# Two-layer trunk: modulated norm, convolution, grouped and latent attention, gated feed-forward

A Trainium2 kernel in Tile, and a series of changes to it. Each change is traced through the code, then its result is given.

The kernel unrolls two layers into a list of `Step` objects, each holding weight blocks, a function and a pump budget. `Feeder` loads blocks into `raw` tiles and splits most of them into F32R `hi` and `lo` halves, and TensorE forms the products hi·hi, hi·lo and lo·hi in PSUM tiles. `Attention.run` walks 16 heads in units, scoring one unit while `pv` handles the unit `LAG` = 4 places earlier, and a negated row maximum enters each score through an extra row that `mrow` names. Deferred work waits in `bgq` and `cvq`, and modulation matmuls are inserted as steps by `bg_step`. The code runs under `manual_schedule`, so each engine keeps the order of the code, and the framework derives semaphore waits and slot reuse from the accesses to each tile.

## The inputs

The reference program's inputs, by name, type and shape:

~~~text
x: float32 [1, 512, 1024]
c: float32 [1, 1024]
ctx: float32 [1, 256, 1024]
c_ctx: float32 [1024]
w_mod: float32 [2, 1024, 6144]
b_mod: float32 [2, 6144]
g_norm1: float32 [2, 1024]
g_norm2: float32 [2, 1024]
w_in: float32 [2, 1024, 5536]
b_gate: float32 [2, 3072]
conv_dw_w: float32 [2, 31, 512]
conv_dw_b: float32 [2, 512]
conv_ln_g: float32 [2, 512]
conv_ln_b: float32 [2, 512]
w_conv_out: float32 [2, 512, 1024]
g_q_a: float32 [2, 384]
w_q_b: float32 [2, 384, 768]
g_kv_a: float32 [2, 256]
w_kv_b: float32 [2, 256, 1024]
g_mla_q: float32 [2, 96]
g_mla_k: float32 [2, 96]
w_mla_o: float32 [2, 512, 1024]
g_gqa_q: float32 [2, 64]
g_gqa_k: float32 [2, 64]
w_gqa_o: float32 [2, 512, 1024]
w_out: float32 [2, 1024, 1024]
w_up: float32 [2, 1024, 5632]
ffn_dw_w: float32 [2, 3, 5632]
ffn_dw_b: float32 [2, 5632]
w_down: float32 [2, 2816, 1024]
~~~

## The kernel

This version passes the check below. Parts that the changes do not touch are left out, as marked.

~~~python
from collections import deque
from contextlib import ExitStack
import concourse.bass as bass
import concourse.tile as tile
from concourse import mybir
from concourse._compat import with_exitstack
F32 = mybir.dt.float32
F32R = mybir.dt.float32r
I32 = mybir.dt.int32
AF = mybir.ActivationFunctionType
ALU = mybir.AluOpType
AX = mybir.AxisListType
L, D, NX, NCTX = 2, 1024, 512, 256
T = NX + NCTX
KD = D // 128
CW, CD = 31, 512
NH = 8
QK, NOPE, ROPE = 96, 64, 32
DFF = 2816
KF = DFF // 128
GROUPS = [6, 6, 5, 5]
EPS = 1e-6
MLA_SCALE = QK ** -0.5
GQA_SCALE = NOPE ** -0.5
RAW_BUFS, SPLIT_BUFS, BIG_BUFS, HALF_BUFS = 4, 4, 42, 11
LAG = 4
PUMP = (1, 2, 4, 5)
POOL_LO = (2, 5)
DVE_HI, DVE_LO = (0,), (3,)
V_BMOD, V_GN1, V_GN2, V_BG = 0, 48, 56, 64
V_CW, V_CB, V_LG, V_LB = 88, 212, 216, 220
V_GQA, V_GKVA, V_FW, V_FB, V_N = 224, 227, 229, 361, 405
G_MQ, G_MK, G_GQ, G_GK = 0, 96, 192, 256
XS, CS = (0, NX, 0), (NX, NCTX, 1)
XA, XB = (0, NX // 2, 0), (NX // 2, NX // 2, 0)
class Step:
    def __init__(self, blocks, fn, budget):
        self.blocks, self.fn, self.budget = blocks, fn, budget
class Feeder:
    def __init__(self, blocks, load, split):
        self.blocks, self.load, self.split = blocks, load, split
        self.n_load = self.n_split = self.n_take = self.n_done = 0
        self.raw, self.ready = {}, {}
        self.kept, self.limit = [], 4
# ... lines 45 to 67 left out
    def release(self):
        if self.n_done < self.n_take:
            i = self.n_done
            self.n_done += 1
            if i not in self.kept:
                (self.ready if self.blocks[i][2] else self.raw).pop(i)
                self.feed()
# ... lines 75 to 78 left out
def trunk_kernel(ctx: ExitStack, tc: tile.TileContext, x_t, ctx_t, cc, vec, grow, ident, rope,
                 w_m0, w_mod, w_a, w_gq, w_kkv, w_gate, w_qb, w_kvb, w_br, w_o, w_up, w_dn, out):
    nc = tc.nc
    uid = [0]
    def nm(s):
        uid[0] += 1
        return f"{s}_{uid[0]}"
    const = ctx.enter_context(tc.tile_pool(name="const", bufs=1))
    rawp = ctx.enter_context(tc.tile_pool(name="rawp", bufs=RAW_BUFS))
    hip = ctx.enter_context(tc.tile_pool(name="hip", bufs=SPLIT_BUFS))
    lop = ctx.enter_context(tc.tile_pool(name="lop", bufs=SPLIT_BUFS))
    bigp = ctx.enter_context(tc.tile_pool(name="bigp", bufs=BIG_BUFS))
    pp = ctx.enter_context(tc.tile_pool(name="pp", bufs=HALF_BUFS))
    smp = ctx.enter_context(tc.tile_pool(name="smp", bufs=12))
    psp = ctx.enter_context(tc.tile_pool(name="psp", bufs=8, space=bass.MemoryType.PSUM))
    drp = ctx.enter_context(tc.tile_pool(name="drp", bufs=1, space=bass.MemoryType.DRAM))
    ctx.enter_context(tc.manual_schedule())
    def big(s, dt=F32):
        return bigp.tile([128, T], dt, tag="big", name=nm(s))
    def half(s, dt=F32):
        return pp.tile([128, 512], dt, tag="half", name=nm(s))
    def small(s):
        return smp.tile([128, 48], F32, tag="sm", name=nm(s))
    def psum(s):
        return psp.tile([128, 512], F32, tag="ps", name=nm(s))
    def dram(s, shape, dt=F32):
        return drp.tile(shape, dt, name=nm(s))
    mm = nc.tensor.matmul
    dma = nc.sync.dma_start
    act = nc.scalar.activation
    V, P = nc.vector, nc.gpsimd
    def cpA(o, i, scale=1.0):
        act(out=o, in_=i, func=AF.Copy, scale=scale)
    def cpV(o, i):
        V.tensor_copy(out=o, in_=i)
    def tt(e, o, a, b, op):
        e.tensor_tensor(out=o, in0=a, in1=b, op=op)
    def stt(o, a, s, b, op0, op1):
        V.scalar_tensor_tensor(out=o, in0=a, scalar=s, in1=b, op0=op0, op1=op1)
    def f(ap):
        return ap.bitcast(F32)
    def warm(func):
        act(out=small("warm")[:, 0:1], in_=ones[:, 0:1], func=func)
    idn = const.tile([128, 128], F32, name="idn")
    ones = const.tile([128, 128], F32, name="ones")
    cs = const.tile([128, KD, 32], F32, name="cs")
    vct = const.tile([128, V_N], F32, name="vct")
    vm = [const.tile([128, V_BG], F32, name=f"vm{l}") for l in range(L)]
    gg = const.tile([128, 320], F32, name="gg")
    mods = [const.tile([128, 48, 2], F32, name=f"mods{l}") for l in range(L)]
    am = [[const.tile([128, KD, 2], F32, name=f"am{l}{i}") for i in range(2)] for l in range(L)]
    mxs = [const.tile([128, 128], F32, name=f"mxs{i}") for i in range(2)]
    kr = const.tile([128, 6, ROPE], F32, name="kr")
    cct = const.tile([128, KD, 2], F32, name="cct")
    gate_d = [[[dram("gd", [128, T]) for _ in range(3)] for _ in range(KD)] for _ in range(L)]
    x_d = [dram("xd", [128, T]) for _ in range(KD)]
    cv_d = [[[dram("cvd", [128, T]) for _ in range(2)] for _ in range(4)] for _ in range(L)]
    og_d = [[[dram("ogd", [128, T]) for _ in range(2)] for _ in range(4)] for _ in range(L)]
    ones_d = dram("ones", [1, T])
    s_d = [[dram("sd", [2, T]) for _ in range(16)] for _ in range(L)]
    steps = []
    def add(blocks, fn, budget=(0, 0)):
        steps.append(Step(blocks, fn, budget))
    def W(ap, n):
        return (ap, n, True)
    def WP(ap, n):
        return (ap, n, True, True)
    def R(ap, n):
        return (ap, n, False)
    def wload(blk):
        ap, n = blk[:2]
        r = rawp.tile([128, 1024], F32, tag="raw", name=nm("raw"))
        dma(r[:, 0:n], ap)
        return r
    def wsplit(blk, r):
        n = blk[1]
        hi = hip.tile([128, 1024], F32R, tag="hi", name=nm("hi"))
        lo = lop.tile([128, 1024], F32R, tag="lo", name=nm("lo"))
        cpA(hi[:, 0:n], r[:, 0:n])
        tt(P if len(blk) > 3 else V, lo[:, 0:n], r[:, 0:n], f(hi[:, 0:n]), ALU.subtract)
        return hi, lo
# ... lines 160 to 198 left out
    def rsqrt(v, n):
# ... lines 200 to 202 left out
        return z["y"]
    def colsum(acc, t0, nt):
        p = psum("cs")
        for t in range(nt):
            mm(p[:, t:t + 1], lhsT=acc[:, (t0 + t) * 128:(t0 + t + 1) * 128], rhs=ones[:, 0:1], start=True, stop=True)
        return p
    def rstd(p, nt, d):
        v = small("rsv")
        V.tensor_scalar(v[:, :nt], p[:, :nt], 1.0 / d, EPS, op0=ALU.mult, op1=ALU.add)
        return rsqrt(v, nt)
    def bcast(o, r, t0, nt, cp=None):
        for s0 in range(0, nt, 4):
            p = psum("bc")
# ... lines 216 to 221 left out
        def __init__(self):
            self.acc, self.seen = big("ssq"), set()
        def add(self, srcs):
            fresh = [s for s in srcs if s[1] not in self.seen]
            rest = [s for s in srcs if s[1] in self.seen]
            for s, c0, n in fresh:
                act(out=self.acc[:, c0:c0 + n], in_=s, func=AF.Square)
                self.seen.add(c0)
            if rest:
                sq = big("sq")
                for s, c0, n in rest:
                    act(out=sq[:, c0:c0 + n], in_=s, func=AF.Square)
                    tt(V, self.acc[:, c0:c0 + n], self.acc[:, c0:c0 + n], sq[:, c0:c0 + n], ALU.add)
    class Norm:
        def __init__(self, l, which, X, chunks):
            self.l, self.which, self.X, self.chunks = l, which, X, chunks
            self.ss, self.r, self.rb, self.H, self.pend = SumSq(), {}, None, None, None
# ... lines 239 to 272 left out
    def first_quad(b, norm, tiles, done):
        H = norm.H
# ... lines 275 to 318 left out
        def fn(b):
            if kt == 0:
                mod_ps[0] = psum("mod")
            p = mod_ps[0]
            for j in range(4):
                mm(p[32 * j:32 * j + 32, :], lhsT=cs[:, kt, :], rhs=b[j // 2][:, (j % 2) * 512:(j % 2 + 1) * 512],
                   start=(kt == 0), stop=(kt == KD - 1), tile_position=(0, 32 * j))
            if kt == KD - 1:
                m = half("mrow")
                cpA(m[:], p[:])
                bgq.append(None)
                bgq.append((0.5, lambda: mod_tail(l, r, m)))
# ... lines 331 to 346 left out
    def mod_fin(j, m):
        q, t = psum("modT"), small("modr")
        for c in range(2):
            nc.tensor.transpose(q[:, c * 128:(c + 1) * 128], m[:, c * 128:(c + 1) * 128], idn[:])
        tv, md = t[:, 0:4].rearrange("p (c s) -> p c s", c=2), mods[0][:, j:j + 9:8, :]
        V.tensor_reduce(out=tv, in_=q[:, 0:256].rearrange("p (c g x) -> p c x g", c=2, g=4)[:, :, 0:2, :],
                        axis=AX.X, op=ALU.add)
        tt(V, md, tv, vm[0][:, V_BMOD + j:V_BMOD + j + 9:8].unsqueeze(2).to_broadcast([128, 2, 2]), ALU.add)
        stt(am[0][0][:, j, :], mods[0][:, KD + j, :], 1.0,
            vm[0][:, V_GN1 + j:V_GN1 + j + 1].to_broadcast([128, 2]), ALU.add, ALU.mult)
    bg = []
    def bg_step(n=1):
        for _ in range(n):
            if bg:
                mod_step(*bg.pop(0))
    st = {}
    def setup():
        st["X"] = []
        for k in range(KD):
            t = big("x")
            dma(t[:, 0:NX], x_t[k * 128:(k + 1) * 128, :])
            dma(t[:, NX:T], ctx_t[k * 128:(k + 1) * 128, :])
            st["X"].append(t)
        dma(cct[:], cc)
        mod_load(0)
        dma(idn[:], ident)
        dma(vm[0][:], vec[0, :, 0:V_BG])
        V.memset(ones[:], 1.0)
        dma(ones_d.rearrange("o (p w) -> (o p) w", w=128), ones[0:T // 128, :])
        V.memset(cs[:], 0.0)
        for m in mxs:
            P.memset(m[:], 0.0)
        st["n1"] = Norm(0, 0, st["X"], [XS, CS])
        n1 = st["n1"] = Norm(0, 0, st["X"], [XS, CS])
        for k in range(KD):
            n1.square(k, [0, 1])
        sg = small("sg")
        act(out=sg[:, 0:16], in_=cct[:].rearrange("p a b -> p (a b)"), func=AF.Sigmoid)
        tt(V, cs[:, :, 0:2], cct[:], sg[:, 0:16].rearrange("p (a b) -> p a b", b=2), ALU.mult)
        n1.r[0] = n1.r[1] = rstd(colsum(n1.ss.acc, 0, T // 128), T // 128, D)
        mod_fin(0, mod_mm(0))
        n1.rb = big("rb")
        st["spread"] = lambda: bcast(n1.rb, n1.r[0], 0, T // 128, cpV)
    def layer(l):
        last = l == L - 1
        qseg = [XS] if last else [XS, CS]
        aseg = [XS, CS]
        n2seg = [XA, XB] if last else [XS, CS]
        nq = 4 if last else 6
        nT = NX if last else T
        vv = vct
        bud = (3.0, 2.5) if last else (4.5, 5.0)
        def vcol(o):
            return vv[:, o:o + 1]
        def gain_load(_):
            dma(vct[:], vec[l])
        if l > 0:
            add([], gain_load)
        def late_loads(_):
            dma(gg[:], grow[l:l + 1, :].to_broadcast([128, 320]))
            tt(V, gg[:, G_MQ:G_MQ + NOPE], gg[:, G_MQ:G_MQ + NOPE], gg[:, G_MK:G_MK + NOPE], ALU.mult)
# ... lines 408 to 416 left out
        def glu_a(j, pa):
            sg, y, acc = st.pop("sg"), big("y"), big("acc")
            onpool = j in (1, 2)
            for p, s in pa:
                c = slice(s[0], s[0] + s[1])
                tt(V, y[:, c], p[:, 0:s[1]], sg[:, c], ALU.mult)
                act(out=acc[:, c], in_=y[:, c], func=AF.Identity,
                    scale=vcol(V_CW + j * CW + CW // 2), bias=vcol(V_CB + j))
            def tap(i):
                def fn():
                    d = i - CW // 2
                    w = vcol(V_CW + j * CW + i)
                    tmp = big("ct") if onpool else None
                    for s in qseg:
                        a0, a1 = s[0] + max(0, -d), s[0] + s[1] - max(0, d)
                        if tmp is None:
                            stt(acc[:, a0:a1], y[:, a0 + d:a1 + d], w, acc[:, a0:a1], ALU.mult, ALU.add)
                        else:
                            cpA(tmp[:, a0:a1], y[:, a0 + d:a1 + d], w)
                            tt(P, acc[:, a0:a1], acc[:, a0:a1], tmp[:, a0:a1], ALU.add)
# ... lines 437 to 460 left out
                def fn(_):
                    if j + 3 < KD:
                        mod_load(j + 3)
                    else:
                        feeder.limit = 1 << 30
                    m = mod_mm(j)
                    gemm(tiles[0], ws[0], n1.H, [j - 1])
                    mod_fin(j, m)
                    for ci in range(2):
                        n1.apply(ci, [j], ci == 1)
                    rest(j - 1)
# ... lines 472 to 498 left out
        for j in range(2, 4):
# ... lines 500 to 508 left out
            add([W(w_a[l, 2 * j + 1], 1024)], afn, bud)
        def latent(k, key, segs, gcol, blk):
            def fn(b):
                pz = [(psum("z"), s) for s in segs]
# ... lines 513 to 530 left out
        def tok(wsrc, nb, kper, ncols, nt, evac, pre=None, tb=None):
            acc = {}
            for bi in range(nb):
                def fn(b, bi=bi):
                    H = st["H"]
                    hi, lo = b[0]
                    if bi == 0:
                        acc["p"] = [psum("tk") for _ in range(nt)]
                    if bi == 1 and pre:
                        pre()
                    kk = [k for k in range(bi * kper, min(KD, (bi + 1) * kper))]
                    for t in range(nt):
                        p, tc_ = acc["p"][t], slice(t * 128, (t + 1) * 128)
                        for i, k in enumerate(kk):
                            w = slice(i * ncols, (i + 1) * ncols)
                            hh, hl = H[k][0][:, tc_], H[k][1][:, tc_]
                            for q, (a, ww) in enumerate(((hh, hi[:, w]), (hh, lo[:, w]), (hl, hi[:, w]))):
                                mm(p[:, 0:ncols], lhsT=a, rhs=ww, start=(k == 0 and q == 0),
                                   stop=(k == KD - 1 and q == 2))
                        if bi == nb - 1:
                            evac(t, p)
                n = min(kper, KD - bi * kper) * ncols
                add([W(wsrc(bi, n), n)], fn, tb[bi] if tb else bud)
        def lat_rstd():
            st["rqa"] = rstd(colsum(st.pop("qass").acc, 0, nq), nq, 384)
            st["rkva"] = rstd(colsum(st.pop("kvass").acc, 0, 6), 6, 256)
        def kkv_evac(t, p):
            if t == 0:
                st["gt"] = [big("gt") for _ in range(6)]
            c = cpV if t == 5 else cpA
            c(kr[:, t, :], p[:, 0:32])
            c(st["gt"][t][:, 512:768], p[:, 32:288])
        def gq_evac(t, p):
            (cpA if t % 2 else cpV)(st["gt"][t][:, 0:512], p[:])
        tok(lambda bi, n: w_kkv[l, :, bi * 864:bi * 864 + n], 3, 3, 288, 6, kkv_evac,
            tb=((3.5, 3.0), (3.5, 3.0), (0.5, 2.0)))
        tok(lambda bi, n: w_gq[l, bi], 4, 2, 512, nq, gq_evac, lat_rstd)
        def rope_kr():
            rp = st["rp"].rearrange("p (t c) -> p t c", c=192)
            q4, tmp = ROPE // 4, half("rt")
            tv = tmp[:, 0:4 * ROPE].rearrange("p (t a b e) -> p t a b e", t=4, a=2, b=2)
            v = kr[:, 0:4, :]
            v5 = v.rearrange("p t (a b e) -> p t a b e", a=2, b=2)
            s5 = rp[:, :, ROPE:2 * ROPE].rearrange("p t (a b e) -> p t a b e", a=2, b=2)
            for a in range(2):
                for bb in range(2):
                    tt(P, tv[:, :, a, bb, :], v5[:, :, a, 1 - bb, :], s5[:, :, a, bb, :], ALU.mult)
            tt(P, v, v, rp[:, :, 0:ROPE], ALU.mult)
            tt(P, v, v, tmp[:, 0:4 * ROPE].rearrange("p (t e) -> p t e", t=4), ALU.add)
        def rope_tok(e, v, nh, dim, t, off):
# ... lines 581 to 593 left out
            tt(e, v, v, tmp[:, 0:nh * dim].rearrange("p (h e) -> p h e", h=nh), ALU.add)
        def head_ss(view, nh, hd, dst):
            sq = half("hs") if nh * hd <= 512 else big("hs")
            sv = sq[:, 0:nh * hd].rearrange("p (h e) -> p h e", h=nh)
            act(out=sv, in_=view, func=AF.Square)
            V.tensor_reduce(out=dst, in_=sv, axis=AX.X, op=ALU.add)
        def qproj(b):
            qa = st["qa"]
            Q = [big("qm") for _ in range(nq)]
# ... lines 603 to 621 left out
                def fn():
                    if t == 0:
                        ss[0] = small("qss")
                    head_ss(st["Q"][t].rearrange("p (h e) -> p h e", h=8), 8, QK, ss[0][:, t * 8:t * 8 + 8])
# ... lines 626 to 637 left out
                def fn():
                    qv = st["Q"][t].rearrange("p (h e) -> p h e", h=8)
                    for h in range(8):
                        stt(qv[:, h, :], qv[:, h, :], y[0][:, t * 8 + h:t * 8 + h + 1], gg[:, G_MQ:G_MQ + QK],
                            ALU.mult, ALU.mult)
                    if t < 4:
                        rope_tok(V, qv[:, :, NOPE:QK], 8, ROPE, t, 0)
# ... lines 645 to 656 left out
                    def fn():
                        if t == 0:
                            ss[0] = small("gss")
                        head_ss(view(t), nh, 64, ss[0][:, t * nh:(t + 1) * nh])
# ... lines 661 to 666 left out
                    def fn():
                        qv = view(t)
                        for h in range(nh):
                            stt(qv[:, h, :], qv[:, h, :], y[0][:, t * nh + h:t * nh + h + 1], gg[:, g0:g0 + 64],
                                ALU.mult, ALU.mult)
                        if t < 4:
                            rope_tok(V, qv, nh, 64, t, 64)
# ... lines 674 to 693 left out
        def ln_start(_):
            acc = [st.pop(("cv", j)) for j in range(4)]
            z = {}
            def a():
                t0, t1 = big("la"), big("lb")
                tt(V, t0[:, :nT], acc[0][:, :nT], acc[3][:, :nT], ALU.add)
                tt(V, t1[:, :nT], acc[1][:, :nT], acc[2][:, :nT], ALU.add)
                tt(V, t0[:, :nT], t0[:, :nT], t1[:, :nT], ALU.add)
                z["s"] = t0
            def b():
                z["pm"] = [(psum("mu"), s) for s in qseg]
                for p, s in z["pm"]:
                    mm(p[:, 0:s[1]], lhsT=ones[:], rhs=z["s"][:, s[0]:s[0] + s[1]], start=True, stop=True)
                z["ss"] = SumSq()
            def c(j):
                def fn():
                    for p, s in z["pm"]:
                        cc_ = slice(s[0], s[0] + s[1])
                        stt(acc[j][:, cc_], p[:, 0:s[1]], -1.0 / CD, acc[j][:, cc_], ALU.mult, ALU.add)
                    z["ss"].add([(acc[j][:, s[0]:s[0] + s[1]], s[0], s[1]) for s in qseg])
                return fn
            def d():
                z["r"] = rstd(colsum(z["ss"].acc, 0, nq), nq, CD)
            def e():
                z["rb"] = big("lrb")
                bcast(z["rb"], z["r"], 0, nq)
            def g(j):
                def fn():
                    a_, sg = acc[j], [half("lsg") for _ in qseg]
                    hi, lo = big("ch", F32R), big("cl", F32R)
                    stt(a_[:, :nT], a_[:, :nT], vcol(V_LG + j), z["rb"][:, :nT], ALU.mult, ALU.mult)
                    for (c0, n, i), t in zip(qseg, sg):
                        act(out=t[:, 0:n], in_=a_[:, c0:c0 + n], func=AF.Sigmoid, bias=vcol(V_LB + j))
                        stt(a_[:, c0:c0 + n], a_[:, c0:c0 + n], vcol(V_LB + j), t[:, 0:n], ALU.add, ALU.mult)
                    cpA(hi[:, :nT], a_[:, :nT])
                    tt(P, lo[:, :nT], a_[:, :nT], f(hi[:, :nT]), ALU.subtract)
                    z["o", j] = hi, lo
                return fn
            def spill(j):
                def fn():
                    for i, t in enumerate(z.pop(("o", j))):
                        dma(cv_d[l][j][i][:, :nT], f(t[:, :nT]))
                return fn
            bgq.append((2.6, a))
            bgq.extend((None, None))
            bgq.append((0.1, b))
            bgq.extend((2.1, c(j)) for j in range(4))
            bgq.extend((None, None))
            bgq.append((2.6, d))
            bgq.extend((None, None))
            bgq.append((0.1, e))
            for j in range(4):
                if j > 1:
                    bgq.append((0, spill(j - 2)))
                bgq.append((2.0, g(j)))
            bgq.extend([None, (0, spill(2)), None, (0, spill(3))])
        def gate_spill():
            for d, o in st.get("gs", []):
                dma(d, o)
            st["gs"] = []
        def gate(i):
            br, m = i % 3, i // 3
            def fn(b):
                gate_spill()
                pz = [(psum("gt"), s) for s in qseg]
                gemm(pz, ktiles(b[0], 0, KD), st["H"])
                for p, s in pz:
                    o = half("go")
                    act(out=o[:, 0:s[1]], in_=p[:, 0:s[1]], func=AF.Sigmoid, bias=vcol(V_BG + br * KD + m))
                    st["gs"].append((gate_d[l][m][br][:, s[0]:s[0] + s[1]], o[:, 0:s[1]]))
                if not (bgq or cvq or st.get("ln")):
                    st["ln"] = True
                    ln_start(None)
            add([W(w_gate[l, br * KD + m], 1024)], fn, bud)
        for i in range(24):
            gate(i)
            if i < 22:
                bg_step()
        def attn_pre(_):
            st.pop("H"), st.pop("ln")
            gate_spill()
        add([], attn_pre)
        def kvproj(b):
            A = Attention()
            st["A"] = A
            A.prologue(0)
            st.pop("gv")()
            kva, r = st.pop("kva"), st["rkva"]
            K = [big("km") for _ in range(6)]
            VT = []
            for t in range(6):
                pk, pv = psum("pk"), psum("pv")
                for p, c0 in ((pk, 0), (pv, 512)):
                    for k in range(2):
                        hh, hl = kva[k][0][:, t * 128:(t + 1) * 128], kva[k][1][:, t * 128:(t + 1) * 128]
                        hi, lo = b[k]
                        for q, (a, w) in enumerate(((hh, hi), (hh, lo), (hl, hi))):
                            mm(p[:], lhsT=a, rhs=w[:, c0:c0 + 512], start=(k == 0 and q == 0),
                               stop=(k == 1 and q == 2))
                cpA(K[t].rearrange("p (h e) -> p h e", h=8)[:, :, 0:NOPE], pk.rearrange("p (h e) -> p h e", h=8))
                if t % 2 == 0:
                    vc_ = big("vc", F32R)
# ... lines 796 to 798 left out
                act(out=v3[:, :, 0:64], in_=p3, func=AF.Copy, scale=r[:, t:t + 1])
                cpA(v3[:, :, 64:65], ones[:, 0:8].unsqueeze(2))
                stt(va[:, 520:712].rearrange("p (h e) -> p h e", e=64), p3[:, 0:3, :], r[:, t:t + 1],
                    f(v3[:, 0:3, 0:64]), ALU.mult, ALU.subtract)
# ... lines 803 to 810 left out
        def k_post():
# ... lines 812 to 814 left out
                def fn():
                    if t == 0:
                        z["ss"] = small("kss")
                    head_ss(K[t].rearrange("p (h e) -> p h e", h=8)[:, :, 0:NOPE], 8, NOPE,
                            z["ss"][:, t * 8:t * 8 + 8])
# ... lines 820 to 838 left out
            def b2():
                z["yr"] = small("kyr")
                tt(V, z["yr"][:], z["y"][:], z["r3"][:], ALU.mult)
            def c(t):
                kv, yt = K[t].rearrange("p (h e) -> p h e", h=8), slice(t * 8, t * 8 + 8)
                def nope():
                    tt(V, kv[:, :, 0:NOPE], kv[:, :, 0:NOPE],
# ... lines 846 to 852 left out
            for t in range(6):
                bgq.extend(c(t))
        def transp(dst, src, t0, n, rows):
            p = psum("tp")
            for i in range(n):
                nc.tensor.transpose(p[0:rows, i * 128:(i + 1) * 128], src(t0 + i), idn[:])
            dst(p, slice(t0 * 128, (t0 + n) * 128), n * 128)
        class Head:
            def max_rows(self, t):
                w, k = self.maxq(t)
                if t in (0, 4):
                    self.m2 = small("mx2")
                for i, (c0, n) in enumerate(((0, 512), (512, 256)) if t < 4 else ((512, 256),)):
                    p = psum("mx")
                    mm(p[:, 0:n], lhsT=w, rhs=k[:, c0:c0 + n], start=True, stop=True)
                    o = 2 * (t % 4) + i
                    V.tensor_reduce(out=self.m2[:, o:o + 1], in_=p[:, 0:n], axis=AX.X, op=ALU.max)
                if t == 3:
                    self.mcat(True)
                if t == 5:
                    self.mcat(False)
            def mcat(self, x):
                mx = mxs[0 if x else 1]
                n = 4 if x else 2
                mv = mx.rearrange("p (a b) -> p a b", b=32)[:, 0:n, 0]
                m3 = self.m2[:, 0:2 * n].rearrange("p (a b) -> p a b", b=2)
                if x:
                    tt(V, mv, m3[:, :, 0], m3[:, :, 1], ALU.max)
                else:
                    cpV(mv, m3[:, :, 0])
            def fin(self, x):
                mx = mxs[0 if x else 1]
                p = psum("mt")
                nc.tensor.transpose(p[:, 0:128], mx[:], idn[:])
                for i in range(4 if x else 2):
                    c0 = (0 if x else 512) + i * 128
                    cpA(self.mrow(slice(c0, c0 + 128)), p[32 * i:32 * i + 1, 0:128], -1.0)
        class GHead(Head):
            scale = GQA_SCALE
            def __init__(self, h):
                self.idx = self.h = h
                self.kv = h // 4
            def trans_a(self):
                h, kv = self.h, self.kv
                if h % 4 == 0:
                    kk, kl = big("kk", F32R), big("kl", F32R)
                    def ksrc(t):
                        return st["gt"][t][:, 512 + 64 * kv:576 + 64 * kv]
                    def kdst(p, c, n):
                        cpA(kk[0:64, c], p[0:64, 0:n])
                        tt(V, kl[0:64, c], p[0:64, 0:n], f(kk[0:64, c]), ALU.subtract)
                        cpV(kk[64:128, c], f(kk[0:64, c]))
                    transp(kdst, ksrc, 0, 4, 64)
                    transp(kdst, ksrc, 4, 2, 64)
                    dma(f(kl[64:65, :]), ones_d)
                    st["gk"] = kk, kl
                self.kk, self.kl = st["gk"]
            def trans_b(self):
                h = self.h
                qs, q2 = big("qs", F32R), big("q2", F32R)
                self.qs, self.q2 = qs, q2
                def src(t):
                    return st["gt"][t][:, 64 * h:64 * h + 64]
                def dst(p, c, n):
                    cpA(qs[0:64, c], p[0:64, 0:n])
                    tt(V, qs[64:128, c], p[0:64, 0:n], f(qs[0:64, c]), ALU.subtract)
                transp(dst, src, 0, 4, 64)
                if not last:
                    transp(dst, src, 4, 2, 64)
                dma(f(q2[0:64, :nT]), f(qs[0:64, :nT]))
            def maxq(self, t):
                return self.qs[:, t * 128:(t + 1) * 128], self.kk
            def mrow(self, c):
                return self.q2[64:65, c]
            def passes(self, kc, qc):
# ... lines 928 to 932 left out
        class MHead(Head):
            scale = MLA_SCALE
            def __init__(self, h):
                self.idx, self.h = h + 8, h
            def mk(self, srct, hi, lo, nt):
                def src(t):
                    return srct[t][:, self.h * QK:(self.h + 1) * QK]
# ... lines 940 to 945 left out
            def trans_a(self):
                self.kh, self.kl = big("kh", F32R), big("kl", F32R)
                dma(f(self.kh[96:97, :]), ones_d)
                self.mk(st["K"], self.kh, self.kl, 6)
            def trans_b(self):
                self.qh, self.ql = big("qh", F32R), big("ql", F32R)
                self.mk(st["Q"], self.qh, self.ql, nq)
            def maxq(self, t):
                return self.qh[0:QK, t * 128:(t + 1) * 128], self.kh[0:QK, :]
            def mrow(self, c):
                return self.qh[96:97, c]
            def passes(self, kc, qc):
# ... lines 958 to 964 left out
        class Attention:
            def __init__(self):
                self.heads = [GHead(h) for h in range(8)] + [MHead(h) for h in range(8)]
                self.units = [(t, True) for t in range(6)] + ([] if last else [(4, False)])
                self.U, self.rc, self.rb, self.pr = {}, {}, {}, {}
                self.o = {}
                self.fast = (14, 15)
                st["om"] = []
            def prologue(self, i):
                hd = self.heads[0]
                if i == 0:
                    warm(AF.Exp)
                    hd.trans_a()
                    hd.trans_b()
                elif i == 2:
                    for t in range(4):
                        hd.max_rows(t)
                    self.heads[1].trans_a()
                    self.heads[1].trans_b()
                elif i == 5:
                    hd.fin(True)
            def score(self, hd, u):
                t, x = u
                p = psum("st")
                if x:
                    ops = hd.passes(slice(t * 128, t * 128 + 128), slice(0, 512))
                    for i, (a, b) in enumerate(ops):
                        mm(p[:], lhsT=a, rhs=b, start=(i == 0), stop=(i == len(ops) - 1))
                else:
                    for e in range(2):
                        ops = hd.passes(slice((4 + e) * 128, (5 + e) * 128), slice(512, 768))
                        for i, (a, b) in enumerate(ops):
                            mm(p[:, e * 256:(e + 1) * 256], lhsT=a, rhs=b, start=(i == 0), stop=(i == len(ops) - 1))
                e, hi, lo = half("pe"), half("ph", F32R), half("pl", F32R)
                act(out=e[:], in_=p[:], func=AF.Exp, scale=hd.scale)
                if t not in DVE_HI:
                    act(out=hi[:], in_=p[:], func=AF.Exp, scale=hd.scale)
                return e, hi, lo
            def low(self, u, pr):
                t, x = u
                e, hi, lo = pr
                if t in DVE_HI:
                    cpV(hi[:], e[:])
                tt(V if t in DVE_LO else P, lo[:], e[:], f(hi[:]), ALU.subtract)
            def pv(self, hd, u, pr):
                t, x = u
                _, hi, lo = pr
# ... lines 1012 to 1070 left out
            def norm4(self, h):
# ... lines 1072 to 1080 left out
                else:
                    st["om"].append((hi, lo))
            def reload(self, n):
                q = st.setdefault("rl", [(k, d, j, i) for k, d in (("cvo", cv_d), ("ogo", og_d)) for j in range(4)
                                         for i in range(2)])
                for _ in range(min(n, len(q))):
# ... lines 1087 to 1090 left out
                    if i == 0:
                        lst.append([t])
                    else:
                        lst[-1].append(t)
            def run(self, _):
                nu = len(self.units)
                seq = [(h, i) for h in range(16) for i in range(nu)]
                prs = {}
                for g in range(len(seq) + LAG):
                    h, i = seq[g] if g < len(seq) else (16, g - len(seq))
                    hd = self.heads[h] if h < 16 else None
                    nx = self.heads[h + 1] if h + 1 < 16 else None
                    if nx and i == nu - 1:
                        nx.fin(True)
                    if hd:
                        prs[g] = self.score(hd, self.units[i])
                    if g >= LAG:
                        ph, pi = seq[g - LAG]
                        self.pv(self.heads[ph], self.units[pi], prs.pop(g - LAG))
                    n2 = self.heads[h + 2] if h + 2 < 16 else None
                    if nx:
                        if i < 4:
                            nx.max_rows(i)
                    if n2 and i == nu - 3:
                        n2.trans_a()
                    if n2 and i == nu - 2:
                        n2.trans_b()
                    if hd and not last:
                        if i == 0:
                            hd.max_rows(4)
                        if i == 1:
                            hd.max_rows(5)
                        if i == 3:
                            hd.fin(False)
                    if hd:
                        self.low(self.units[i], prs[g])
                    if 2 <= h < 16:
                        if last and i == 0:
                            self.norm2(h - 2)
                        if i == (3 if last else 2) and not (last and h == 15):
                            self.norm3(h - 2)
                        if i == (4 if last else 3) and not (last and h == 15):
                            self.norm4(h - 2)
                    if last and h == 16 and i == 0:
                        self.norm3(13)
                    if last and h == 16 and i == 2:
                        self.norm4(13)
                    if not last and 1 <= h < 15 and i == nu - 1:
                        self.norm2(h - 1)
                    if h < 6 and i in PUMP:
# ... lines 1141 to 1144 left out
                    if h == 8 and i == LAG:
                        for k in ("gt", "vg", "gk"):
                            st.pop(k)
                    if h == 13 and i == nu - 1:
                        st.pop("Q"), st.pop("K")
                    if (h == 13 and i == nu - 1) or h in (14, 15):
                        self.reload(1 if h == 15 or 1 < i < nu - 1 else 2)
                    if h == 15 and i == nu - 2:
                        self.quick_a(14)
                    if h == 15 and i == nu - 1:
                        self.quick_b(14)
                    if h == 16 and i == 1:
                        gates_a(0)
                        gates_b(0)
                st.pop("VT"), st.pop("rl")
                self.heads = None
        add([], lambda b: st["A"].run(b))
        def gates_a(m):
            r = {}
            for br in (0, 2):
                r[br, 0] = half("gx")
                dma(r[br, 0][:], gate_d[l][m][br][:, 0:512])
            if not last:
                t = half("gc")
                for i, br in enumerate((0, 2)):
                    r[br, 1] = t[:, i * 256:(i + 1) * 256]
                    dma(r[br, 1], gate_d[l][m][br][:, 512:768])
            st["ga", m] = r
        def gates_b(m):
            r = {(1, 0): half("gx")}
            dma(r[1, 0][:], gate_d[l][m][1][:, 0:512])
            if not last:
                r[1, 1] = half("gc")
                dma(r[1, 1][:, 0:256], gate_d[l][m][1][:, 512:768])
# ... lines 1179 to 1203 left out
        def merge_b(m):
            def fn(b):
# ... lines 1206 to 1217 left out
                if m >= KD - 2:
                    X = st.setdefault("X", [])
# ... lines 1220 to 1249 left out
        def project(wsrc, nk, key, gcol, norm, segs, after, on_end):
# ... lines 1251 to 1267 left out
            def quad(m):
                def fn(b):
                    acts = st[key][:nk]
                    ws = [ktiles(b[i], 0, nk) for i in range(4)]
                    N = st[norm]
# ... lines 1273 to 1327 left out
        def up(j):
            if j == 0:
                def fn(b):
                    n2 = st["nn"]
                    tiles, full = [], []
                    for i in range(4):
                        if last:
                            p = psum("up")
                            tiles.append([(p[:, s[0]:s[0] + s[1]], s) for s in n2seg])
                            full.append([(p, XS)])
                        else:
                            full.append([(psum("up"), s) for s in qseg])
                            tiles.append(full[-1])
                    def done(i):
                        (ffn_a if i % 2 else ffn_g)(i // 2, full[i])
                    first_quad(b, n2, tiles, done)
                    st["H2"] = n2.H
                    st.pop("nn")
                add([WP(w_up[l, i], 1024) for i in range(4)], fn)
            elif j > 1:
                def one(i):
                    def fn(b):
                        pz = [(psum("up"), s) for s in qseg]
                        gemm(pz, ktiles(b[0], 0, KD), st["H2"])
                        (ffn_a if i else ffn_g)(j, pz)
                    add([W(w_up[l, 2 * j + i], 1024)], fn, (1, 0))
                one(0)
                one(1)
                bg_step()
        j0 = done = 0
        for gi, gn in enumerate(GROUPS):
            end = gi == len(GROUPS) - 1
            while done < min(KF, j0 + gn + 1):
                up(done)
                done += 1
            def after_d(m, end=end):
                x = st["X"][m]
                if end and last:
                    dma(out[m * 128:(m + 1) * 128, :], x[:, :NX])
                elif end:
                    dma(x_d[m][:], x[:])
            def end_d(gn=gn, end=end):
                del st["G"][:gn]
            if end:
                def ending(_):
                    st.pop("H2")
                    if not last:
                        warm(AF.Sigmoid)
                        st["n1"] = Norm(1, 0, st["X"], aseg)
                add([], ending)
            project(lambda m, j0=j0, gn=gn: w_dn[l, m, :, j0 * 128:(j0 + gn) * 128], gn, "G", 40,
                    "n1" if end and not last else None, aseg, after_d, end_d)
            j0 += gn
    setup()
    bg += [(0, r, kt) for r in (1, 2) for kt in range(KD)]
    bg += [(1, r, kt) for r in range(3) for kt in range(KD)]
    for l in range(L):
        layer(l)
    feeder.blocks = [b for s in steps for b in s.blocks]
    for s in steps:
        b = feeder.take(len(s.blocks))
        pump(*s.budget)
        s.fn(b)
        while feeder.n_done < feeder.n_take:
            feeder.release()
def _prep(i):
    import numpy as np
    def kt(w, k, n):
        l = w.shape[0]
        return w.reshape(l, k, 128, n // 128, 128).transpose(0, 3, 2, 1, 4).reshape(l, n // 128, 128, k * 128)
    def pk(v, k):
        return v.reshape(L, k, 128).transpose(0, 2, 1)
    w_in = i["w_in"]
    o = np.cumsum([0, 2 * CD, 384, 256, ROPE, 512, 128, 128, 3 * D])
    sec = [w_in[:, :, o[j]:o[j + 1]] for j in range(8)]
    glu, qa, kva, kr, gq, gk, gv, gate = sec
    a = {}
    a["x_t"] = i["x"][0].T
    a["ctx_t"] = i["ctx"][0].T
    a["cc"] = np.stack([i["c"][0].reshape(KD, 128).T, i["c_ctx"].reshape(KD, 128).T], axis=2)
    cw = i["conv_dw_w"].reshape(L, CW, 4, 128).transpose(0, 3, 2, 1).reshape(L, 128, 4 * CW)
    fw = i["ffn_dw_w"].reshape(L, 3, 2 * KF, 128).transpose(0, 3, 2, 1).reshape(L, 128, 6 * KF)
    a["vec"] = np.concatenate([
        pk(i["b_mod"], 48), pk(i["g_norm1"], 8), pk(i["g_norm2"], 8), pk(i["b_gate"], 24), cw,
        pk(i["conv_dw_b"], 4), pk(i["conv_ln_g"], 4), pk(i["conv_ln_b"], 4), pk(i["g_q_a"], 3),
        pk(i["g_kv_a"], 2), fw, pk(i["ffn_dw_b"], 2 * KF)], axis=2)
    a["grow"] = np.concatenate([i["g_mla_q"], i["g_mla_k"], i["g_gqa_q"], i["g_gqa_k"]], axis=1)
    a["ident"] = np.eye(128, dtype=np.float32)
    tok = np.arange(NX)
    tabs = []
    for dim in (ROPE, NOPE):
# ... lines 1419 to 1445 left out
_ORDER = ["x_t", "ctx_t", "cc", "vec", "grow", "ident", "rope", "w_m0", "w_mod", "w_a", "w_gq", "w_kkv", "w_gate",
          "w_qb", "w_kvb", "w_br", "w_o", "w_up", "w_dn"]
def kernel(**inputs):
# ... lines 1449 to 1456 left out
    for name in _ORDER:
        a = prepared[name]
        arrays[f"in_{name}_dram"] = a
        args.append(nc.dram_tensor(f"in_{name}_dram", a.shape, _mybir.dt.from_np(a.dtype), kind="ExternalInput").ap())
    args.append(nc.dram_tensor("out_0_dram", (D, NX), _mybir.dt.from_np(_np.dtype("float32")), kind="ExternalOutput").ap())
# ... lines 1462 to 1467 left out
~~~

## The check

Each version is built for the chip and then run in the instruction-level simulator with its race detector on. The run must end, and the outputs must be finite and agree with the reference within bounds. A version can fail by a data race (a PSUM bank conflict among them), a semaphore race, a deadlock, NaN or inf, wrong values, a read of memory that it has not written, or a refusal by the build. The simulator fills memory that was never written with NaN and refuses most reads of bytes that still belong to an earlier tile. Tile gives a tile its slot at its first write; tiles of one tag take their slots in the order in which the code first writes them, while other ready work may be reordered; a deadlock over slots is found when the kernel is built.

## Change 1, to the kernel above

~~~diff
--- before.py
+++ after.py
@@ -1120,8 +1120,6 @@
                             hd.max_rows(4)
                         if i == 1:
                             hd.max_rows(5)
-                        if i == 3:
-                            hd.fin(False)
                     if hd:
                         self.low(self.units[i], prs[g])
                     if 2 <= h < 16:
~~~

The change removes the call `hd.fin(False)` that `run` makes at `i == 3` of each head when `last` is false. Two things are to be checked: whether the tiles that `max_rows(4)`, `max_rows(5)` and `mcat(False)` write are still released in order, and whether columns 512 to 768 of the row `mrow` returns in `q2` or `qh` are written before `score` reads them for unit `(4, False)`.

`max_rows(4)` takes `small("mx2")`, and `max_rows(5)` ends in `mcat(False)`, whose `cpV(mv, m3[:, :, 0])` is the last reader of `self.m2`. Each `psum("mx")` is read by the `V.tensor_reduce` after it. `mxs[1]` is a constant tile that never rotates. Of the rotating tiles the removed call took one, a `psum("mt")` tile, and it copied that tile into the row, so these slots still come free in order.

In layer 0 head 0 is a `GHead`, and its `q2` is a `big` tile. `trans_b` fills `q2[0:64, :nT]`, and `fin(True)` fills row 64 in four blocks, columns 0 to 512. Columns 512 to 768 of that row belong to `fin(False)`, with `c0` 512 and 640, and its call is gone.

With `nu` equal to 7, unit `(4, False)` is scored at `i == 6` over `slice(512, 768)`. `trans_a` put ones in `kl[64:65, :]`, so partition 64 enters the contraction. The matmul reads 256 unwritten columns in a slot that earlier `big` tiles, such as those of `ln_start`, have used. On a chip leftover bytes would replace the negated maximum.

Verdict: it reads memory that it has not written, or goes out of bounds.

Result: the version read memory that it had not written, or went out of bounds.

~~~text
RuntimeError: Attempt to read data for sbuf tensor q2_784_4576 (id: 553) accessed memory that's potentially conflicting with
  - ch_720_4162 (line 97, id: 502)
~~~

## Change 2, to the kernel above

~~~diff
--- before.py
+++ after.py
@@ -136,6 +136,7 @@
     og_d = [[[dram("ogd", [128, T]) for _ in range(2)] for _ in range(4)] for _ in range(L)]
     ones_d = dram("ones", [1, T])
     s_d = [[dram("sd", [2, T]) for _ in range(16)] for _ in range(L)]
+    m_d = [[dram("md", [1, T]) for _ in range(16)] for _ in range(L)]
     steps = []
     def add(blocks, fn, budget=(0, 0)):
         steps.append(Step(blocks, fn, budget))
@@ -374,8 +375,6 @@
         V.memset(ones[:], 1.0)
         dma(ones_d.rearrange("o (p w) -> (o p) w", w=128), ones[0:T // 128, :])
         V.memset(cs[:], 0.0)
-        for m in mxs:
-            P.memset(m[:], 0.0)
         st["n1"] = Norm(0, 0, st["X"], [XS, CS])
         n1 = st["n1"] = Norm(0, 0, st["X"], [XS, CS])
         for k in range(KD):
~~~

The change declares DRAM tiles `m_d`, which no code shown uses, and removes from `setup` the loop that zeroes both `mxs` tiles. Two things are to be checked: whether every value that `fin` copies into `mrow` from the transpose of `mx` depends only on columns that `mcat` has written, and whether the `m_d` tiles, which have no accessor, are accepted by the build.

`fin` transposes all of `mx`, then copies only `p[32 * i:32 * i + 1, 0:128]`. The Trainium skill's TensorE page gives a transpose as `in.T @ identity`, so row 32i of `p` comes from column 32i of `mx` alone. `mcat` writes `mx.rearrange("p (a b) -> p a b", b=32)[:, 0:n, 0]`: columns 0, 32, 64 and 96 for `n` = 4, columns 0 and 32 for `n` = 2, on all partitions. `fin(True)` copies four rows and `fin(False)` two.

The sources are written as well: `o` covers 0 to 7 for `t < 4`, and is 0 and 2 for `t` = 4 and 5, where `m3[:, :, 0]` reads. For head 0, `prologue` calls `max_rows` at its `i == 2` and `fin(True)` at its `i == 5`. In `run`, `mcat(True)` comes at `i == 3` and `nx.fin(True)` at `i == nu - 1`; `mcat(False)` comes at `i == 1` and `hd.fin(False)` at `i == 3`. The `mxs` tiles lie in `const`, the first pool opened, with `bufs=1` and a place for the whole kernel, so their bytes never belonged to an earlier tile. The simulator gives NaN for the unwritten columns, and that NaN reaches only rows of `p` that are not copied.

`m_d` declares 32 tiles of `[1, T]` with unique names. None has an accessor, so no release is pending.

Verdict: it passes the check.

Result: the version passed the check.

## Change 3, on top of change 2

~~~diff
--- before.py
+++ after.py
@@ -90,9 +90,20 @@
     bigp = ctx.enter_context(tc.tile_pool(name="bigp", bufs=BIG_BUFS))
     pp = ctx.enter_context(tc.tile_pool(name="pp", bufs=HALF_BUFS))
     smp = ctx.enter_context(tc.tile_pool(name="smp", bufs=12))
-    psp = ctx.enter_context(tc.tile_pool(name="psp", bufs=8, space=bass.MemoryType.PSUM))
+    mnp = ctx.enter_context(tc.tile_pool(name="mnp", bufs=4))
     drp = ctx.enter_context(tc.tile_pool(name="drp", bufs=1, space=bass.MemoryType.DRAM))
     ctx.enter_context(tc.manual_schedule())
+    banks = {"open": []}
+    def psum_layout(single, double):
+        for c in reversed(banks["open"]):
+            c.__exit__(None, None, None)
+        uid[0] += 1
+        banks["open"] = []
+        for key, n, w in (("one", single, 1), ("two", double, 2)):
+            if n:
+                c = tc.tile_pool(name=f"ps{key}{uid[0]}", bufs=n, space=bass.MemoryType.PSUM, reuse_waits="tile")
+                banks[key] = c.__enter__()
+                banks["open"].append(c)
     def big(s, dt=F32):
         return bigp.tile([128, T], dt, tag="big", name=nm(s))
     def half(s, dt=F32):
@@ -100,7 +111,9 @@
     def small(s):
         return smp.tile([128, 48], F32, tag="sm", name=nm(s))
     def psum(s):
-        return psp.tile([128, 512], F32, tag="ps", name=nm(s))
+        return banks["one"].tile([128, 512], F32, tag="ps", name=nm(s))
+    def psum2(s):
+        return banks["two"].tile([128, 1024], F32, tag="pd", name=nm(s))
     def dram(s, shape, dt=F32):
         return drp.tile(shape, dt, name=nm(s))
     mm = nc.tensor.matmul
@@ -127,7 +140,6 @@
     gg = const.tile([128, 320], F32, name="gg")
     mods = [const.tile([128, 48, 2], F32, name=f"mods{l}") for l in range(L)]
     am = [[const.tile([128, KD, 2], F32, name=f"am{l}{i}") for i in range(2)] for l in range(L)]
-    mxs = [const.tile([128, 128], F32, name=f"mxs{i}") for i in range(2)]
     kr = const.tile([128, 6, ROPE], F32, name="kr")
     cct = const.tile([128, KD, 2], F32, name="cct")
     gate_d = [[[dram("gd", [128, T]) for _ in range(3)] for _ in range(KD)] for _ in range(L)]
@@ -766,11 +778,12 @@
             add([W(w_gate[l, br * KD + m], 1024)], fn, bud)
         for i in range(24):
             gate(i)
-            if i < 22:
+            if i < 16:
                 bg_step()
         def attn_pre(_):
             st.pop("H"), st.pop("ln")
             gate_spill()
+            psum_layout(6, 1)
         add([], attn_pre)
         def kvproj(b):
             A = Attention()
@@ -860,32 +873,21 @@
             def max_rows(self, t):
                 w, k = self.maxq(t)
                 if t in (0, 4):
-                    self.m2 = small("mx2")
-                for i, (c0, n) in enumerate(((0, 512), (512, 256)) if t < 4 else ((512, 256),)):
-                    p = psum("mx")
-                    mm(p[:, 0:n], lhsT=w, rhs=k[:, c0:c0 + n], start=True, stop=True)
-                    o = 2 * (t % 4) + i
-                    V.tensor_reduce(out=self.m2[:, o:o + 1], in_=p[:, 0:n], axis=AX.X, op=ALU.max)
-                if t == 3:
-                    self.mcat(True)
-                if t == 5:
-                    self.mcat(False)
-            def mcat(self, x):
-                mx = mxs[0 if x else 1]
-                n = 4 if x else 2
-                mv = mx.rearrange("p (a b) -> p a b", b=32)[:, 0:n, 0]
-                m3 = self.m2[:, 0:2 * n].rearrange("p (a b) -> p a b", b=2)
-                if x:
-                    tt(V, mv, m3[:, :, 0], m3[:, :, 1], ALU.max)
+                    self.mn = mnp.tile([128, 8], F32R, tag="mn", name=nm("mn"))
+                if t < 4:
+                    p, n = psum2("mx"), T
+                    for c0, cn in ((0, 512), (512, 256)):
+                        mm(p[:, c0:c0 + cn], lhsT=w, rhs=k[:, c0:c0 + cn], start=True, stop=True)
                 else:
-                    cpV(mv, m3[:, :, 0])
-            def fin(self, x):
-                mx = mxs[0 if x else 1]
-                p = psum("mt")
-                nc.tensor.transpose(p[:, 0:128], mx[:], idn[:])
-                for i in range(4 if x else 2):
-                    c0 = (0 if x else 512) + i * 128
-                    cpA(self.mrow(slice(c0, c0 + 128)), p[32 * i:32 * i + 1, 0:128], -1.0)
+                    p, n = psum("mc"), NCTX
+                    mm(p[:, 0:n], lhsT=w, rhs=k[:, NX:T], start=True, stop=True)
+                V.tensor_reduce(out=self.mn[:, t % 4:t % 4 + 1], in_=p[:, 0:n], axis=AX.X, op=ALU.max, negate=True)
+                if t in (3, 5):
+                    t0, nt = (0, 4) if t == 3 else (4, 2)
+                    c = slice(t0 * 128, (t0 + nt) * 128)
+                    md = m_d[l][self.idx][0:1, c]
+                    dma(md.rearrange("o (t p) -> (o p) t", p=128), f(self.mn[:, 0:nt]))
+                    dma(f(self.mrow(c)), md)
         class GHead(Head):
             scale = GQA_SCALE
             def __init__(self, h):
@@ -980,8 +982,6 @@
                         hd.max_rows(t)
                     self.heads[1].trans_a()
                     self.heads[1].trans_b()
-                elif i == 5:
-                    hd.fin(True)
             def score(self, hd, u):
                 t, x = u
                 p = psum("st")
@@ -1099,8 +1099,6 @@
                     h, i = seq[g] if g < len(seq) else (16, g - len(seq))
                     hd = self.heads[h] if h < 16 else None
                     nx = self.heads[h + 1] if h + 1 < 16 else None
-                    if nx and i == nu - 1:
-                        nx.fin(True)
                     if hd:
                         prs[g] = self.score(hd, self.units[i])
                     if g >= LAG:
@@ -1119,8 +1117,6 @@
                             hd.max_rows(4)
                         if i == 1:
                             hd.max_rows(5)
-                        if i == 3:
-                            hd.fin(False)
                     if hd:
                         self.low(self.units[i], prs[g])
                     if 2 <= h < 16:
@@ -1377,6 +1373,7 @@
             project(lambda m, j0=j0, gn=gn: w_dn[l, m, :, j0 * 128:(j0 + gn) * 128], gn, "G", 40,
                     "n1" if end and not last else None, aseg, after_d, end_d)
             j0 += gn
+    psum_layout(8, 0)
     setup()
     bg += [(0, r, kt) for r in (1, 2) for kt in range(KD)]
     bg += [(1, r, kt) for r in range(3) for kt in range(KD)]
@@ -1389,6 +1386,8 @@
         s.fn(b)
         while feeder.n_done < feeder.n_take:
             feeder.release()
+    for c in reversed(banks["open"]):
+        c.__exit__(None, None, None)
 def _prep(i):
     import numpy as np
     def kt(w, k, n):
~~~

The change sends negated row maxima through `m_d` instead of `mxs` and `fin`, re-partitions PSUM with `psum_layout`, and limits `bg_step` in the gate loop to 16 calls. Two things are to be checked: whether each `m_d` write lands before its read into `mrow`, and that before `score`, and whether "ps" tiles live together after `attn_pre`, including those in `up` and `project`, fit six banks.

`max_rows` stores `f(self.mn[:, 0:nt])` into `md`, then issues `dma(f(self.mrow(c)), md)`. Both access one `m_d[l][self.idx]` range, so the framework makes the second wait for the first to complete, and the `score` matmul wait for the second. `max_rows(5)` stands at `i == 1`, unit `(4, False)` at `i == 6`. This place holds.

`bg` holds 16 + 24 = 40 entries. In layer 0 the gate loop takes 16 and `up` takes 20, for `j` from 2 to 21, leaving `(1, 2, 4)` to `(1, 2, 7)` for layer 1's gate loop. The `psum("mod")` tile opened at `(1, 2, 0)` stays held until `kt == KD - 1` there.

Layer 1's `w_kkv` `tok` precedes those gates, still under `psum_layout(6, 1)`. `mod` and five `psum("tk")` tiles fill six slots; the sixth's matmul, `t` = 5 at `bi` = 0, waits. The five are freed by `evac` at `bi == nb - 1`, after matmuls behind it, and the TensorE page says matmuls start in program order. `mod` needs still later matmuls. No slot can come free: a deadlock.

Verdict: it deadlocks.

Result: the version deadlocked.

~~~text
DeadlockException: Deadlock detected!
Tile tk_2612_14304 (needed by I-14350, InstMatmult from kernel.py::559) is waiting for a slot of tag 'ps' of pool 'psone798' (bufs=6); all of that tag's slots are held by mod_2349_12723, tk_2607_14299, tk_2608_14300, tk_2609_14301, tk_2610_14302, tk_2611_14303.
Tile hi_2613_14359 (needed by I-14361, InstActivation from kernel.py::124) is waiting for a slot of tag 'hi' of pool 'hip' (bufs=4); all of that tag's slots are held by hi_2572_14082, hi_2581_14129, hi_2591_14203, hi_2601_14279.
Tile raw_2615_14363 (needed by I-14364, InstDMACopy from kernel.py::164) is waiting for a slot of tag 'raw' of pool 'rawp' (bufs=4); all of that tag's slots are held by raw_2574_14086, raw_2583_14133, raw_2593_14207, raw_2603_14283.
[cut]
~~~
